# A change to a kernel

A Trainium2 kernel in Tile for eight cores. Each change is traced through the code before it is run; then its result is given, and at the end why.

## The inputs

From the reference program:

~~~python
D_MODEL = 2048
BATCH = 1
SEQ = 512
DEPTH = 1
N_MIXERS = 4
HEAD_DIM = 128
N_HEADS = D_MODEL // HEAD_DIM
D_FF = 4 * D_MODEL
EPS = 1e-6
NEG = -1e30
BIG = 1e4
CONV_WIDTH = 3
NSA_KV_GROUPS = 4
NSA_HPG = N_HEADS // NSA_KV_GROUPS
CMP_LEN = 32
CMP_STRIDE = 16
SEL_LEN = 64
SEL_TOPK = 16
WINDOW = 512
Q_BLOCK = 128
SEL_Q_CHUNK = 64
POOL_WINDOWS = (2, 4, 8, 16)
POOL_GROUP = D_MODEL // len(POOL_WINDOWS)
NSA_IN_WIDTH = N_HEADS * HEAD_DIM + 6 * NSA_KV_GROUPS * HEAD_DIM + 3 * N_HEADS
kernel_name = 'hybrid_interleaved_conv_nsa_pool_stickbreak'
_drawn_inputs = setup_float32
def setup_float32(seed: int = 0) -> dict:
    key = jax.random.key(0)
    ks = iter(jax.random.split(key, 32))
    f32 = jnp.float32
    D, dh, L = D_MODEL, HEAD_DIM, CMP_LEN
    nA, nB, nC, nD = (_n_layers_of(kd) for kd in range(N_MIXERS))
    def nrm(shape, fan_in, mult=1.0):
        return jax.random.normal(next(ks), shape, f32) * (mult * fan_in ** -0.5)
    def gain(shape):
        return 1.0 + 0.05 * jax.random.normal(next(ks), shape, f32)
    return {
        'x': jax.random.normal(next(ks), (BATCH, SEQ, D), f32),
        'mix_norm': gain((DEPTH, D)),
        'mlp_norm': gain((DEPTH, D)),
        'mlp_w1': nrm((DEPTH, D, D_FF), D),
        'mlp_w2': nrm((DEPTH, D_FF, D), D_FF),
        'conv_w_in': nrm((nA, D, 3 * D), D),
        'conv_w': nrm((nA, CONV_WIDTH, D), CONV_WIDTH),
        'conv_w_out': nrm((nA, D, D), D),
        'nsa_w_in': nrm((nB, D, NSA_IN_WIDTH), D),
        'nsa_q_gain': gain((nB, dh)),
        'nsa_k_gain': gain((nB, 3, dh)),
        'nsa_cmp_pos': 0.5 * jax.random.normal(next(ks), (nB, 2, L, dh), f32),
        'nsa_cmp_w1': nrm((nB, 2, L * dh, dh), L * dh),
        'nsa_cmp_w2': nrm((nB, 2, dh, dh), dh),
        'nsa_w_out': nrm((nB, N_HEADS * dh, D), N_HEADS * dh),
        'pool_w': nrm((nC, len(POOL_WINDOWS), POOL_GROUP, POOL_GROUP), POOL_GROUP),
        'pool_scale': gain((nC, D)),
        'sb_w_in': nrm((nD, D, 3 * N_HEADS * dh), D),
        'sb_q_gain': gain((nD, dh)),
        'sb_k_gain': gain((nD, dh)),
        'sb_w_out': nrm((nD, N_HEADS * dh, D), N_HEADS * dh),
    }
def setup_float32(seed=0):
    import zlib
    import numpy as np
    out = dict(_drawn_inputs(seed))
    spreads = {}
    factors = {}
    for name, (base, spread) in spreads.items():
        noise = np.random.default_rng([zlib.crc32(name.encode()), seed]).standard_normal(out[name].shape)
        drawn = base * np.exp(spread * noise) if base else spread * noise
        out[name] = jnp.asarray(drawn.astype(out[name].dtype))
    for name, factor in factors.items():
        out[name] = (out[name] * factor).astype(out[name].dtype)
    return out
def setup_inputs():
    return {k: jnp.asarray(v).astype(jnp.bfloat16) for k, v in setup_float32(0).items()}
~~~

## The kernel

This version passes the check below.

~~~python
from concourse import bass, mybir
from concourse.masks import make_identity
D, S, NCORE, FF = 2048, 512, 8, 8192
CH = D // NCORE
FC = FF // NCORE
KT = D // 128
H = S // 2
EPS = 1e-6
BF, F32 = mybir.dt.bfloat16, mybir.dt.float32
ALU = mybir.AluOpType
ACTF = mybir.ActivationFunctionType
ENG = mybir.EngineType
EVENS_ODDS = list(range(0, KT, 2)) + list(range(1, KT, 2))
CORES = ("core_a", "core_b", "hbm")
GROUPS = [list(range(8))]
def input_shard_spec():
    return {
        "conv_w_out": (None, None, CORES),
        "mlp_w1": (None, None, CORES),
        "mlp_w2": (None, None, CORES),
    }
def kernel(tc, ins, outs):
    nc = tc.nc
    out = outs[0]
    x = ins["x"][0]
    w_in = ins["conv_w_in"][0].rearrange("(k p) (j c) -> p k j c", p=128, j=3)
    w_out = ins["conv_w_out"][0].rearrange("(k p) c -> p k c", p=128)
    w1 = ins["mlp_w1"][0].rearrange("(k p) c -> p k c", p=128)
    w2 = ins["mlp_w2"][0].rearrange("(r f p) c -> p r f c", p=128, r=8)
    with (
        tc.tile_pool(name="const", bufs=1) as const,
        tc.tile_pool(name="wts", bufs=1) as wts,
        tc.tile_pool(name="act", bufs=1) as act,
        tc.tile_pool(name="big", bufs=8) as big,
        tc.tile_pool(name="mid", bufs=4) as mid,
        tc.tile_pool(name="tmp", bufs=2) as tmp,
        tc.tile_pool(name="ps", bufs=1, space=bass.MemoryType.PSUM) as ps,
        tc.manual_schedule(engines={ENG.PE, ENG.SP, ENG.Activation, ENG.DVE}),
    ):
        def bank(i, dt=F32):
            return ps.tile([128, 512 if dt == F32 else 1024], dt, tag=f"b{i}", name=f"b{i}")
        count = [0]
        def gather(dst, src):
            dst = dst[:]
            count[0] += 1
            with tc.collective(replica_groups=GROUPS, shared_outs=[dst], sems=1, stream=f"s{count[0] % 4}") as cc:
                (recv,) = cc.sems
                inc = cc.remote_dma_broadcast_einops(dst, src, remote_sem=recv, repeat="R p f -> S p R f")
                cc.wait_inc(recv, inc, acquire=[dst])
        local = [list(range(4)), list(range(2))]
        xr = [act.tile([128, 2, len(local[h]) * 128], BF, tag=f"s{2 - h}", name=f"xr{h}") for h in range(2)]
        xo = act.tile([128, 4, CH], BF, name="xo")
        grow = const.tile([KT, 128], BF, name="grow")
        rows = const.tile([4, 2 * 128], BF, name="rows")
        junk = const.tile([128, 512], BF, name="junk")
        nc.vector.memset(junk[:], 0.0)
        warm = const.tile([128, 2], F32, name="warm")
        nc.vector.memset(warm[:], 1.0)
        ident = const.tile([128, 128], BF, name="ident")
        make_identity(nc, ident[:])
        ones = const.tile([128, 1], BF, name="ones")
        nc.gpsimd.memset(ones[:], 1.0)
        xc = x.rearrange("(c p) d -> p c d", p=128)
        gain_rows = ins["mix_norm"][0].rearrange("(k p) -> k p", p=128)
        order = local[0] + [k for k in EVENS_ODDS if k not in local[0]]
        win = [big.tile([128, 4, 3, CH], BF, tag="big", name=f"win{g}") for g in range(4)]
        def wk(k, j, m):
            i = order.index(k)
            return win[i // 4][:, i % 4, j, m * 128 : (m + 1) * 128]
        def paced(dst, src, after):
            d = nc.sync.dma_start(dst, src)
            if after is not None:
                tc.add_manual_dep(d.ins, after.ins.name, mybir.DependencyInfo(mybir.DependencyClass.Sync, mybir.DependencyReason.DATA), reason="pace loads")
        def load_win(i, after=None, n=2):
            for i in range(i, i + n):
                paced(win[i // 4][:, i % 4], w_in[:, order[i], :, own], after)
        nc.scalar.dma_start(xr[0][:], xc[:, 0:2, 0 : len(local[0]) * 128])
        nc.scalar.dma_start(grow[:], gain_rows)
        nc.scalar.sqrt(warm[:], warm[:])
        pid = nc.sync.partition_id()
        own = bass.ds(pid * CH, CH)
        load_win(0, n=1)
        nc.sync.dma_start(xo[:, 0:2, :], xc[:, 0:2, own])
        load_win(1)
        nc.sync.dma_start(xr[1][:], xc[:, 2:4, 0 : len(local[1]) * 128])
        load_win(3)
        wo = wts.tile([128, KT, CH], BF, name="wo")
        w1s = wts.tile([128, KT, FC], BF, name="w1s")
        w2s = wts.tile([128, 8, 8, CH], BF, name="w2s")
        loads1 = [(w1s[:, k : k + 4, q : q + 256], w1[:, k : k + 4, q : q + 256]) for q in range(0, FC, 256) for k in range(0, KT, 4)]
        loads2 = loads1[12:] + [(w2s[:, f // 2, r : r + 4, :], w2[:, r : r + 4, f // 2, :]) for f in range(0, 16, 2) for r in (0, 4)]
        wps = bank(0)
        for _ in range(6):
            nc.tensor.matmul(wps[:], junk[:, 0:128], junk[:], start=True, stop=True)
        gains = const.tile([128, KT], F32, name="gains")
        pid_v = nc.vector.partition_id()
        own_gain = [gains[:, bass.ds(pid_v * 2 + m, 1)] for m in range(2)]
        vec = const.tile([128, 8], F32, name="vec")
        xL = [act.tile([128, len(local[h]), H], BF, tag=f"s{3 + h}", name=f"xL{h}") for h in range(2)]
        xT0 = [mid.tile([128, 8, H], BF, tag="mid", name=f"xT0{m}") for m in range(2)]
        xT1 = big.tile([128, KT, H], BF, tag="big", name="xT1")
        xT1v = xT1[:].rearrange("p (r m) t -> p r m t", r=8)
        xoT = act.tile([128, 2, 2, H], BF, name="xoT")
        xsh = act.tile([128, 2, 2, H], BF, tag="s0", name="xsh")
        rb = const.tile([128, S], F32, name="rb")
        rb2 = const.tile([128, S], F32, name="rb2")
        def rowcols(i, dst, src, n, times=1):
            vps = bank(i, BF)
            for m in range(times):
                nc.tensor.transpose(vps[:, m * n : (m + 1) * n], src[:, m * 128 : (m + 1) * 128], ident[0:n, 0:n])
            nc.vector.tensor_copy(dst[:, 0 : n * times], vps[:, 0 : n * times])
        def own_transposed(tps, h, m):
            for c in range(2):
                nc.tensor.transpose(tps[:, (2 * m + c) * 128 : (2 * m + c + 1) * 128], xo[:, 2 * h + c, m * 128 : (m + 1) * 128], ident[:])
        def own_evac(tps, h, m):
            ev = nc.vector.tensor_scalar(xsh[:, h, m, :], tps[:, m * H : (m + 1) * H], own_gain[m], None, ALU.mult)
            nc.scalar.copy(xoT[:, h, m, :], tps[:, m * H : (m + 1) * H])
            return ev
        rowcols(5, gains, grow, KT)
        def local_transposed(tps, src, ks):
            for i, k in enumerate(ks):
                for c in range(2):
                    nc.tensor.transpose(tps[:, (2 * i + c) * 128 : (2 * i + c + 1) * 128], src[:, c, k * 128 : (k + 1) * 128], ident[:])
        def local_evac(tps, h, ks):
            for i, k in enumerate(ks):
                piece = tps[:, i * H : (i + 1) * H]
                if k % 2 == 0:
                    nc.vector.tensor_scalar(xL[h][:, k, :], piece, gains[:, k : k + 1], None, ALU.mult)
                else:
                    nc.scalar.mul(xL[h][:, k, :], piece, gains[:, k : k + 1])
        pieces = [(6, local[0][0:1]), (7, local[0][1:2]), (3, local[0][2:])]
        tpl = [bank(i, BF) for i, ks in pieces]
        for tps, (_, ks) in zip(tpl, pieces):
            local_transposed(tps, xr[0], ks)
            local_evac(tps, 0, ks)
        own_act = bass.ds(nc.scalar.partition_id() * CH, CH)
        def xT(k):
            return xL[0][:, k, :] if k in local[0] else xT0[k % 2][:, k // 2, :]
        def shared_stats(sumsq, tag):
            st = const.tile([128, 8], BF, name=f"st{tag}")
            nc.vector.tensor_copy(st[:, 0:4], sumsq[:])
            nc.vector.tensor_tensor(st[:, 4:8], sumsq[:], st[:, 0:4], ALU.subtract)
            SS = const.tile([128, 8, 8], BF, name=f"SS{tag}")
            gather(SS, st[:])
            return SS
        def mean_eps(SS, tag):
            r = const.tile([128, 4], F32, name=f"r{tag}")
            nc.vector.tensor_reduce(r[:], SS[:].rearrange("p r (h c) -> p c r h", h=2), mybir.AxisListType.XY, ALU.add)
            nc.vector.tensor_scalar(r[:], r[:], 1.0 / D, EPS, ALU.mult, ALU.add)
            return r
        def share_sumsq():
            ss = const.tile([128, 4], F32, name="ss")
            for c in range(4):
                scr = tmp.tile([128, CH], BF, tag="scr", name="scr")
                nc.scalar.activation(scr[:], xo[:, c, :], ACTF.Square, accum_out=ss[:, c : c + 1])
            return shared_stats(ss, "x")
        def rstds(SSx):
            rstd = mean_eps(SSx, "x")
            nc.vector.reciprocal(rstd[:], rstd[:])
            nc.scalar.sqrt(rstd[:], rstd[:])
            hl = const.tile([128, 2, 4], BF, name="hl")
            nc.vector.tensor_copy(hl[:, 0, :], rstd[:])
            nc.vector.tensor_tensor(hl[:, 1, :], rstd[:], hl[:, 0, :], ALU.subtract)
            return hl
        def rstds_by_row(hl):
            rps = bank(7)
            for c in range(4):
                for i in range(2):
                    nc.tensor.matmul(rps[:, c * 128 : (c + 1) * 128], hl[:, i, c : c + 1].to_broadcast([128, 128]), ident[:], start=i == 0, stop=i == 1)
            nc.scalar.copy(rb[:], rps[:])
            for h in range(2):
                nc.vector.tensor_tensor(rb2[:, h * H : (h + 1) * H], rb[:, h * H : (h + 1) * H], rb[:, h * H : (h + 1) * H], ALU.mult)
        tap = lambda t, m: vec[:, 4 * m + t : 4 * m + t + 1]
        ysh = act.tile([128, 2, 2, H], BF, tag="s1", name="ysh")
        u = [act.tile([128, S + 2], F32, name=f"u{m}") for m in range(2)]
        for m in range(2):
            nc.vector.memset(u[m][:, 0:2], 0.0)
        Y = [[None, None], [None, None]]
        def conv(h, parts):
            a, b = h * H, (h + 1) * H
            ys = [tmp.tile([128, H], F32, name="y", tag="y") for _ in parts]
            now = lambda m: u[m][:, 2 + a : 2 + b]
            for m, pc, pv in parts:
                nc.vector.tensor_tensor(now(m), pc, rb2[:, a:b], ALU.mult)
            for m, pc, pv in parts:
                nc.vector.tensor_tensor(now(m), now(m), pv, ALU.mult)
            for (m, pc, pv), y in zip(parts, ys):
                nc.vector.tensor_scalar(y[:], now(m), tap(2, m), None, ALU.mult)
            for t in (1, 0):
                for (m, pc, pv), y in zip(parts, ys):
                    nc.vector.scalar_tensor_tensor(y[:], u[m][:, t + a : t + b], tap(t, m), y[:], ALU.mult, ALU.add)
            for y in ys:
                nc.vector.tensor_tensor(y[:], y[:], rb[:, a:b], ALU.mult)
            return ys
        def gate(h, m, y, pb):
            nc.vector.tensor_tensor(ysh[:, h, m, :], y[:], pb, ALU.mult)
            Y[h][m] = mid.tile([128, 8, H], BF, tag="mid", name=f"Y{h}{m}")
            gather(Y[h][m], ysh[:, h, m, :])
        accs = [[], []]
        def acc(h, m, j):
            if h == 1 and j == 0:
                return accs[1][2 + m][:, 0:H]
            return accs[h][2][:, m * H : (m + 1) * H] if j == 0 else accs[h][m][:, (j - 1) * H : j * H]
        def contract(h, k, src, first, last, groups):
            for m, j in groups:
                mm = nc.tensor.matmul(acc(h, m, j), wk(k, j, m), src, start=first and (j == 1 or (j == 0 and (m == 0 or h == 1))), stop=last and (j == 2 or (j == 0 and (m == 1 or h == 1))))
            return mm
        def share_own(m):
            tpo = bank(7 - m, BF)
            own_transposed(tpo, 0, m)
            ev = own_evac(tpo, 0, m)
            gather(xT0[m], xsh[:, 0, m, :])
            return ev
        groups = [(0, 1), (0, 2), (0, 0), (1, 1), (1, 2), (1, 0)]
        accs[0] = [bank(i) for i in range(3)]
        for i, k in enumerate(order):
            mm = contract(0, k, xT(k), i == 0, i == KT - 1, groups)
            if i == 0:
                ev = share_own(0)
                load_win(5, ev)
            if i == len(local[0]) - 2:
                tpl = bank(6, BF)
                local_transposed(tpl, xr[1], local[1])
                local_evac(tpl, 1, local[1])
            if i == len(local[0]) - 1:
                load_win(7, ev, n=3)
                accs[1] = [bank(i) for i in range(3, 6)]
                for k1 in local[1]:
                    mm = contract(1, k1, xL[1][:, k1, :], k1 == 0, False, groups[:5])
                    if k1 == 1:
                        ev = share_own(1)
                nc.sync.dma_start(xo[:, 2:4, :], xc[:, 2:4, own])
                load_win(10, ev)
                nc.scalar.dma_start(rows[0:3, :], ins["conv_w"][0, :, own_act])
                nc.scalar.dma_start(rows[3:4, :], ins["mlp_norm"][0:1, own_act])
                SSx = share_sumsq()
            if i == 4:
                load_win(12, mm)
            if i == 6:
                load_win(14, mm)
            if i == 10:
                tpo = bank(7, BF)
                for m in range(2):
                    own_transposed(tpo, 1, m)
                for m in range(2):
                    nc.vector.tensor_scalar(xsh[:, 1, m, :], tpo[:, m * H : (m + 1) * H], own_gain[m], None, ALU.mult)
                    gather(xT1v[:, :, m, :], xsh[:, 1, m, :])
                nc.scalar.copy(xoT[:, 1].rearrange("p m t -> p (m t)"), tpo[:, 0 : 2 * H])
                rowcols(6, vec, rows, 4, 2)
                hl = rstds(SSx)
            if 10 <= i < 14:
                q = slice(4 * i - 40, 4 * i - 36)
                paced(wo[:, q, :], w_out[:, q, :], mm)
        rstds_by_row(hl)
        ys = conv(0, [(m, acc(0, m, 1), acc(0, m, 2)) for m in range(2)])
        for m in range(2):
            gate(0, m, ys[m], acc(0, m, 0))
        n = 0
        rest = [k for k in EVENS_ODDS if k not in local[1]]
        for m, j in ((0, 1), (0, 2), (1, 1), (1, 2), (0, 0), (1, 0)):
            if (m, j) == (1, 0):
                accs[1].append(bank(2))
                rest += local[1]
            for i, k in enumerate(rest):
                mm = contract(1, k, xL[1][:, k, :] if k in local[1] else xT1[:, k, :], i == 0 and len(rest) == KT, i == len(rest) - 1, [(m, j)])
                if i % 7 == 6 and n < 10:
                    paced(*loads1[n], mm)
                    n += 1
            if j == 2:
                Y[1][m] = conv(1, [(m, acc(1, m, 1), acc(1, m, 2))])[0]
            if j == 0:
                gate(1, m, Y[1][m], acc(1, m, 0))
        x1T = act.tile([128, 2, S], BF, tag="s3", name="x1T")
        zsh = act.tile([128, 2, 2, H], BF, tag="s0", name="zsh")
        sq1 = act.tile([128, 2, 2, H], BF, tag="s2", name="sq1")
        Z = [[None, None], [None, None]]
        for h in range(2):
            for m in range(2):
                p = bank((6, 7, 0, 1)[2 * h + m])
                for mk in range(2):
                    for r in range(8):
                        mm = nc.tensor.matmul(p[:, 0:H], wo[:, 2 * r + mk, m * 128 : (m + 1) * 128], Y[h][mk][:, r, :], start=mk == 0 and r == 0, stop=mk == 1 and r == 7)
                    if h == 0 and n < 12:
                        paced(*loads1[n], mm)
                        n += 1
                t = tmp.tile([128, H], F32, name="t", tag="y")
                nc.vector.tensor_tensor(t[:], p[:, 0:H], xoT[:, h, m, :], ALU.add)
                nc.vector.tensor_scalar(zsh[:, h, m, :], t[:], vec[:, 4 * m + 3 : 4 * m + 4], None, ALU.mult)
                Z[h][m] = act.tile([128, 8, H], BF, name=f"Z{h}{m}")
                gather(Z[h][m], zsh[:, h, m, :])
                nc.scalar.copy(x1T[:, m, h * H : (h + 1) * H], t[:])
                nc.scalar.activation(sq1[:, h, m, :], t[:], ACTF.Square)
        def stats1():
            ssp = bank(4)
            for c in range(4):
                for m in range(2):
                    nc.tensor.matmul(ssp[:, c : c + 1], sq1[:, c // 2, m, (c % 2) * 128 : (c % 2 + 1) * 128], ones[:], start=m == 0, stop=m == 1)
            ssb = const.tile([128, 4], F32, name="ssb")
            nc.vector.tensor_copy(ssb[:], ssp[:, 0:4])
            SS.append(shared_stats(ssb, "1"))
        def by_token(c):
            tps = bank(5 + c % 2, BF)
            for m in range(2):
                nc.tensor.transpose(tps[:, m * 128 : (m + 1) * 128], x1T[:, m, c * 128 : (c + 1) * 128], ident[:])
            nc.vector.tensor_copy(x1[:, c, :], tps[:, 0:CH])
        SS = []
        x1 = act.tile([128, 4, CH], F32, name="x1")
        ash = act.tile([128, 2, 8, H], BF, name="ash")
        A = [[None] * 4 for _ in range(2)]
        n = 0
        for h in range(2):
            for f in range(8):
                p = bank((2, 3, 0, 1)[f % 4])
                for mk in range(2):
                    for r in range(8):
                        mm = nc.tensor.matmul(p[:, 0:H], w1s[:, 2 * r + mk, f * 128 : (f + 1) * 128], Z[h][mk][:, r, :], start=mk == 0 and r == 0, stop=mk == 1 and r == 7)
                for _ in range(2 if h == 0 and f < 4 else 1):
                    paced(*loads2[n], mm)
                    n += 1
                relu = tmp.tile([128, H], F32, name="relu", tag="y")
                nc.scalar.activation(relu[:], p[:, 0:H], ACTF.Relu)
                nc.vector.tensor_tensor(ash[:, h, f, :], relu[:], relu[:], ALU.mult)
                if h == 1 and f == 0:
                    stats1()
                if h == 1 and 2 <= f < 6:
                    by_token(f - 2)
                if f % 2:
                    A[h][f // 2] = big.tile([128, 8, 2 * H], BF, tag="big", name=f"A{h}{f}")
                    gather(A[h][f // 2], ash[:, h, f - 1 : f + 1, :].rearrange("p f t -> p (f t)"))
        r2 = mean_eps(SS[0], "1")
        nc.vector.reciprocal(r2[:], r2[:])
        osh = act.tile([128, 4, CH], BF, tag="s1", name="osh")
        b = 4
        for c in range(4):
            h, o = c // 2, (c % 2) * 128
            for lo, hi in ((0, 256),) if c < 3 else ((0, 192), (192, 256)):
                p = bank(b)
                b += 1
                for f in range(8):
                    for r in range(8):
                        nc.tensor.matmul(p[:, 0 : hi - lo], A[h][f // 2][:, r, (f % 2) * H + o : (f % 2) * H + o + 128], w2s[:, f, r, lo:hi], start=f == 0 and r == 0, stop=f == 7 and r == 7)
                b %= 8
                nc.vector.scalar_tensor_tensor(osh[:, c, lo:hi], p[:, 0 : hi - lo], r2[:, c : c + 1], x1[:, c, lo:hi], ALU.mult, ALU.add)
                if lo == 0:
                    O = mid.tile([128, 8, CH], BF, tag="mid", name=f"O{c}")
                gather(O[:, :, lo:hi], osh[:, c, lo:hi])
            nc.sync.dma_start(out[0, c * 128 : (c + 1) * 128, :].rearrange("p (r f) -> p r f", r=8), O[:])
~~~

## The check

Each version is built for the chip and then run in the instruction-level simulator with its race detector on. The run must end, and the outputs must be finite and agree with the reference within bounds. A version can fail by a data race, a semaphore race, a deadlock, NaN or inf, wrong values, a read of memory that it has not written, or a refusal by the build. The simulator fills memory that was never written with NaN and refuses most reads of bytes that still belong to an earlier tile. Tile gives a tile its slot at its first write; tiles of one tag take their slots in the order in which the code first writes them, while other ready work may be reordered; a deadlock over slots is found when the kernel is built.

## Change 1, to the kernel above

~~~diff
--- before.py
+++ after.py
@@ -47,7 +47,7 @@
                 (recv,) = cc.sems
                 inc = cc.remote_dma_broadcast_einops(dst, src, remote_sem=recv, repeat="R p f -> S p R f")
                 cc.wait_inc(recv, inc, acquire=[dst])
-        local = [list(range(4)), list(range(2))]
+        local = [list(range(3)), list(range(3))]
         xr = [act.tile([128, 2, len(local[h]) * 128], BF, tag=f"s{2 - h}", name=f"xr{h}") for h in range(2)]
         xo = act.tile([128, 4, CH], BF, name="xo")
         grow = const.tile([KT, 128], BF, name="grow")
~~~

### Trace

1. The diff has one hunk, `local = [list(range(4)), list(range(2))]` becoming `[list(range(3)), list(range(3))]`. It alters the widths of `xr[0]`, `xr[1]` (tags s2, s1) and `xL[0]`, `xL[1]` (s3, s4), the list `order` and so `wk`, the transposes into banks 3, 6, 7, the trigger trips `len(local[0]) - 2` and `- 1`, and the list `rest` with its length.

2. Does the SBUF space hold? `xr` becomes 2·384·2 = 1536 B on both tags, under the 2048 B of `sq1`, `ysh` and `osh`. `xL[0]` is 1536 B under `x1T`'s 2048. Only s4 grows, 1024 to 1536 B. Sum per partition: const 6618, wts 8192+32768+32768 = 73728, act 12288 (six 2048 B slots) + 1536 + 4112 + 16384 + 4096 + 8192 = 46608, big 8·8192 = 65536, mid 4·4096 = 16384, tmp 2·512 + 2·1024 = 3072. The total is 211946, or 212160 with each tile rounded up to 32 B. The Trainium skill's SBUF page gives 224 KiB less 16 KiB, about 208 KiB. It fits by about 670 B on the printed allocations; anything `make_identity` might allocate is not printed.

3. Do weights and positions agree? `order` is [0,1,2,4,6,8,10,12,14,3,5,…,15], 16 entries. The `load_win` calls cover 0; 1,2; 3,4; 5,6; 7–9; 10,11; 12,13; 14,15. Every position is loaded once, and `wk` uses the same `order`.

4. Local pieces: `pieces` gives k=0 to bank 6, k=1 to bank 7, k=2 to bank 3, each 256 columns. At i=1, `local_transposed(tpl, xr[1], local[1])` writes 3·256 = 768 of bank 6's 1024 BF columns and reads `xr[1]` columns up to 384, its new width. All in bounds. At i=3, `xT(4)` reads `xT0[0][:, 2, :]`, gathered at i=0; k=3 at i=9 reads `xT0[1][:, 1, :]`, gathered by `share_own(1)` at i=2.

5. Is the early h=1 accumulation still whole? At i=2, k1 runs 0, 1, 2 with start only at 0, and `share_own(1)` still fires at k1=1 on bank 6. Later `rest` is the 13 tiles outside 0–2, so `i == 0 and len(rest) == KT` is false and the five groups continue their sums. For (1,0), `rest += local[1]` makes 16 and starts bank 2 afresh. Each product appears once.

6. The length 13 also drives loading: `if i % 7 == 6 and n < 10: paced(*loads1[n], mm)`. With 14 entries the trips i=6 and i=13 give two loads per group, ten after five groups. With 13 entries i ends at 12, so only i=6 fires: five groups give n=5. The sixth group has 16 entries, fires at i=6 and i=13, and leaves n=7.

7. Does the next block catch up? `if h == 0 and n < 12: paced(*loads1[n], mm)` stands inside `for mk in range(2)`, under `if`-guard h=0. For h=0 it runs for (m,mk) = (0,0), (0,1), (1,0), (1,1): four times, n = 7→11. The limit 12 is not reached. `loads1[0]` to `loads1[10]` are issued; `loads1[11]` is not.

8. Is `loads1[11]` issued elsewhere? `loads2 = loads1[12:] + …` begins at 12, and the MLP resets n to 0 over `loads2` (12 loads in h=0, 8 in h=1, all 20). So entry 11 has no issuer. The list runs q outer (0,256,512,768) and k inner (0,4,8,12), so entry 11 is q=512, k=12: `w1s[:, 12:16, 512:768]`.

9. Who reads those bytes? At f=4, `w1s[:, 2 * r + mk, f * 128 : (f + 1) * 128]` takes columns 512–639, and r=6, mk=0 gives row 12. r=6 and 7 with both mk cover rows 12–15, and f=5 covers 640–767. `w1s` is the only tile of its name in a one-buffer pool, and no other line writes it. The bytes are never written, so the stationary operand is the NaN fill.

10. Weighing: layout, banks, accumulation and space close. The missing load is certain on every schedule, since the Python counter fixes it. The first symptom should be the matmul at h=0, f=4 reading an unwritten part of `w1s`; a report as NaN is the alternative label for the same fault. The forecast is failure by a read of unwritten memory.

Verdict before the run: it reads memory that it has not written, or goes out of bounds (chance of passing: 3 in 100).

### Result

The version read memory that it had not written, or went out of bounds.

~~~text
concourse.bass_interp.WorkerFailure: Worker process crashed during simulation: 1 (exit code 1), 2 (exit code 1), 3 (exit code 1), 4 (exit code 1), 5 (exit code 1), 6 (exit code 1), 7 (exit code 1), 8 (exit code 1)
Worker 1 raised RuntimeError: Attempt to read data for sbuf tensor w1s_150 (id: 20) accessed memory that's uninitialized
(The other workers' errors are in this exception's `raised`, and on stderr.)
~~~

## Trying a fix

Steps 6 to 9 found this fault. The message's `w1s_150` is the tile `w1s`, left without `loads1[11]` because n stops at 11. The repair must restore two loads per 13-entry group; changing the modulus mends the count where the shortened `rest` broke it.

~~~diff
--- before.py
+++ after.py
@@ -264,5 +264,5 @@
             for i, k in enumerate(rest):
                 mm = contract(1, k, xL[1][:, k, :] if k in local[1] else xT1[:, k, :], i == 0 and len(rest) == KT, i == len(rest) - 1, [(m, j)])
-                if i % 7 == 6 and n < 10:
+                if i % 6 == 5 and n < 10:
                     paced(*loads1[n], mm)
                     n += 1
~~~

With 13 entries, i=5 and i=11 fire, so five groups issue ten loads. The sixth is held by `n < 10`, and the h=0 output block issues entries 10 and 11. All twelve pieces are then written once, before `loads2` starts at 12. No space is added, and the pacing edges point back to earlier matmuls. What remains is a race or wrong value later in the run, hidden until now; the traced sums and banks make that unlikely. Chance of passing: 92 in 100.

The patched version passed the check.

The run confirms that with `i % 6 == 5` the version with the 3/3 split passes the check; the patched version was not run on a chip. The patch cures the fault: all twelve loads are issued again. It keeps the whole split, though it still depends on the group length. Two loads per 13-entry group are one way and not a must, as the try had it: only the total of twelve before the reads counts. Dropping `h == 0` from `if h == 0 and n < 12` would be another place to mend, untested.

## Why change 1 failed

The deciding rule comes from the code: every `loads1` entry must be issued before the matmuls that read its slice of `w1s`; entries 12 to 15 come through `loads2`, before f=6 reads them. Before the change, 14-entry groups brought n to 10, and the output block then brought it to 12. A chip would be harmed too: by the code, those weights never arrive, so leftover SBUF bytes would be multiplied.

The trace in hindsight. The forecast was right. Steps 6 to 8 decided it, and their counts recount exactly. Step 9's rows 12–15 and columns 512–767 also hold. Step 2's sum recounts to 211946 B, or 212160 B rounded; it leaves `make_identity` open as unprinted. That the simulation ran, and that the patched version passed with the same split, settles the doubt about space and bears out the layout checks of steps 3 to 5 for the simulator.

To carry over. When a change alters the length of a list whose loop also issues loads on some of its trips, as `i % 7 == 6` does here, recount how many loads that loop issues and compare the total, with the next block's own trips added, with the index at which the following list of loads begins.
